# A change to a kernel

A Trainium2 kernel in Tile. Each change is traced through the code before it is run; then its result is given, and at the end why.

## The inputs

From the reference program:

~~~python
D_MODEL = 1024
BATCH = 1
SEQ = 1024
DEPTH = 1
GM_WIDTH = D_MODEL
GM_GROUPS = 8
GM_GROUP_DIM = GM_WIDTH // GM_GROUPS
GM_CHUNK = 128
SSM_D_INNER = 2 * D_MODEL
SSM_HEAD_DIM = 64
SSM_HEADS = SSM_D_INNER // SSM_HEAD_DIM
SSM_GROUPS = 8
SSM_HEADS_PER_GROUP = SSM_HEADS // SSM_GROUPS
SSM_STATE = 128
SSM_CONV = 4
SSM_CHUNK = 128
SSM_CONV_DIM = SSM_D_INNER + 2 * SSM_GROUPS * SSM_STATE
N_BRANCH = 2
SPLITS = (
    GM_WIDTH,
    2 * GM_WIDTH,
    3 * GM_WIDTH,
    3 * GM_WIDTH + SSM_D_INNER,
    3 * GM_WIDTH + SSM_D_INNER + SSM_CONV_DIM,
    3 * GM_WIDTH + SSM_D_INNER + SSM_CONV_DIM + SSM_HEADS,
    3 * GM_WIDTH + SSM_D_INNER + SSM_CONV_DIM + SSM_HEADS + D_MODEL,
)
N_IN = 3 * GM_WIDTH + SSM_D_INNER + SSM_CONV_DIM + SSM_HEADS + N_BRANCH * D_MODEL
EPS = 1e-6
kernel_name = "hybrid_gmlp_ssd_gated_merge"
_drawn_inputs = setup_inputs
def setup_inputs(seed: int = 0) -> dict:
    key = jax.random.key(seed)
    ks = jax.random.split(key, 24)
    nrm = jax.random.normal
    L, D = DEPTH, D_MODEL
    dt0 = jnp.exp(jax.random.uniform(ks[10], (L, SSM_HEADS), minval=np.log(1e-3), maxval=np.log(1e-1)))
    return {
        "x": nrm(ks[0], (BATCH, SEQ, D), jnp.float32),
        "c": nrm(ks[1], (BATCH, D), jnp.float32),
        "ada_w": nrm(ks[2], (L, D, 3 * D), jnp.float32) * D ** -0.5,
        "ada_b": 0.01 * nrm(ks[3], (L, 3 * D), jnp.float32),
        "norm_w": 1.0 + 0.1 * nrm(ks[4], (L, D), jnp.float32),
        "w_in": nrm(ks[5], (L, D, N_IN), jnp.float32) * D ** -0.5,
        "gm_ln_w": 1.0 + 0.1 * nrm(ks[6], (L, GM_WIDTH), jnp.float32),
        "gm_ln_b": 0.01 * nrm(ks[7], (L, GM_WIDTH), jnp.float32),
        "gm_ws": nrm(ks[8], (L, GM_GROUPS, GM_CHUNK, GM_CHUNK), jnp.float32) * GM_CHUNK ** -0.5,
        "gm_bs": 1.0 + 0.1 * nrm(ks[9], (L, GM_GROUPS, GM_CHUNK), jnp.float32),
        "conv_w": nrm(ks[11], (L, SSM_CONV, SSM_CONV_DIM), jnp.float32) * SSM_CONV ** -0.5,
        "conv_b": 0.01 * nrm(ks[12], (L, SSM_CONV_DIM), jnp.float32),
        "dt_bias": dt0 + jnp.log(-jnp.expm1(-dt0)),
        "a_log": jnp.log(jax.random.uniform(ks[13], (L, SSM_HEADS), minval=1.0, maxval=16.0)),
        "d_skip": 1.0 + 0.1 * nrm(ks[14], (L, SSM_HEADS), jnp.float32),
        "ssm_norm_w": 1.0 + 0.1 * nrm(ks[15], (L, SSM_D_INNER), jnp.float32),
        "w_proj_a": nrm(ks[16], (L, GM_WIDTH, D), jnp.float32) * GM_WIDTH ** -0.5,
        "w_proj_b": nrm(ks[17], (L, SSM_D_INNER, D), jnp.float32) * SSM_D_INNER ** -0.5,
        "w_out": nrm(ks[18], (L, D, D), jnp.float32) * D ** -0.5,
        "final_norm_w": 1.0 + 0.1 * nrm(ks[19], (D,), jnp.float32),
    }
def setup_inputs(seed=0):
    import zlib
    import numpy as np
    out = dict(_drawn_inputs(seed))
    spreads = {}
    factors = {'ada_b': 5.493,
     'gm_ln_w': 3.422,
     'gm_ln_b': 39.527,
     'conv_b': 24.003,
     'd_skip': 20.294,
     'gm_bs': 2.72}
    for name, (base, spread) in spreads.items():
        noise = np.random.default_rng([zlib.crc32(name.encode()), seed]).standard_normal(out[name].shape)
        drawn = base * np.exp(spread * noise) if base else spread * noise
        out[name] = __import__('jax').numpy.asarray(drawn.astype(out[name].dtype))
    for name, factor in factors.items():
        out[name] = (out[name] * factor).astype(out[name].dtype)
    return out
~~~

## The kernel

This version passes the check below. Parts that the changes do not touch are left out, as marked.

~~~python
from contextlib import ExitStack
import concourse.bass as bass
import concourse.tile as tile
from concourse import mybir
from concourse._compat import with_exitstack
from concourse.masks import make_identity
F32 = mybir.dt.float32
F32R = mybir.dt.float32r
I32 = mybir.dt.int32
AF = mybir.ActivationFunctionType
ALU = mybir.AluOpType
PSUM = bass.MemoryType.PSUM
DRAM = bass.MemoryType.DRAM
P = 128
D = 1024
S = 1024
KT = D // P
NCH = S // P
NG = 8
HPG = 4
# ... lines 21 to 35 left out
):
    nc = tc.nc
    V, A, G, PE = nc.vector, nc.scalar, nc.gpsimd, nc.tensor
# ... lines 39 to 45 left out
    acs_d = dt_([NG, 4, HPG, 256], "acs_d")
# ... lines 47 to 59 left out
    pin = tc.keep_in_program_order
    def mm(acc, l, r, first=True, last=True):
        pin(PE.matmul(acc, l, r, start=first, stop=last))
    def tp(dst, src, idn):
        pin(PE.transpose(dst, src, idn))
    def f32(t):
        return t.bitcast(F32)
# ... lines 67 to 106 left out
    BN = ("b11", "b21", "t2", "t1", "t3", "b22", "t4")
    bop = {}
    for nm in BN:
# ... lines 110 to 118 left out
    def last_split(nm):
        hi, lo, t = bop[nm][0][3], bop[nm][1][3], hfs[{"t1": (3, 0), "t2": (7, 1), "t3": (3, 1), "t4": (7, 0)}[nm]]
        pin(A.copy(hi, t))
        pin(V.tensor_sub(lo, t, f32(hi)))
# ... lines 123 to 127 left out
    with tc.tile_pool(name="p0", bufs=1, reuse_waits="tile") as p0:
# ... lines 129 to 150 left out
        at = 0
        for src, n in [(c, 8), (norm_w, 8), (ada_b, 24)]:
            load(pk[at : at + n, :], src[0].rearrange("(r q) -> r q", q=P))
            at += n
# ... lines 155 to 161 left out
        def load_w0(n):
            k = KS[n]
            raw = p0.tile([P, W0], F32, name=f"w0r{n}", tag="w0r", bufs=2)
            hi = p0.tile([P, W0], F32R, name=f"w0h{n}", tag="w0h", bufs=2)
            lo = p0.tile([P, W0], F32R, name=f"w0l{n}", tag="w0l", bufs=2)
            load(raw, w_in[k * P : (k + 1) * P, COL_DT : COL_DT + W0])
            wk[n] = (raw, hi, lo)
        def split_w0(n):
            raw, hi, lo = wk[n]
            pin(A.copy(hi, raw))
            pin(V.tensor_sub(lo, raw, f32(hi)))
# ... lines 173 to 181 left out
        at = 0
        for src, n in [(conv_b, 32), (ssm_norm_w, 16), (gm_ln_w, 8), (gm_ln_b, 8)]:
            load(pkb[at : at + n, 0], src[0].rearrange("(r q) -> r q", q=P))
            at += n
# ... lines 186 to 197 left out
        def matvec(n):
# ... lines 199 to 204 left out
            pin(V.tensor_copy(row, pm[:, 0:256]) if n == 0 else A.copy(row, pm[:, 0:256]))
# ... lines 206 to 240 left out
        def t_split(nm, k, t):
            hi, lo = bop[nm][0][k], bop[nm][1][k]
            A.copy(hi, t)
            V.tensor_sub(lo, t, f32(hi))
# ... lines 245 to 256 left out
        def t_parts(k):
            t_split("t3", k, hfs[k, 1])
            t_split("t4", k, hfs[k + 4, 0])
        def last_sums(step):
            b11, b12, b21, b22 = hfs[3, 0], hfs[3, 1], hfs.get((7, 0)), hfs.get((7, 1))
            if step == 0:
                V.tensor_sub(b11, b12, b11)
            elif step == 1:
                pin(V.tensor_sub(b12, b22, b12))
                pin(V.tensor_sub(b22, b22, b11))
                last_split("t1")
            else:
                pin(V.tensor_sub(b21, b21, b22))
        def first_products(n):
            raw, wh, wl = wk[n]
            for h in halves(n):
                hh, hl = hhs[n, h]
                for lw, r in ((wh, hh), (wl, hh), (wh, hl)):
                    for i, c0 in enumerate((0, 32, 160)):
                        mm(accs[i][h], lw[:, c0 : c0 + P], r, n == 0 and lw is wh and r is hh,
# ... lines 277 to 313 left out
            for t in range(4, NCH):
                normed(t, half, A if t > 5 else V)
        split_w0(1)
        def prepare(n):
            if n == 1:
                return {
                    9: lambda: (warm(6), transposes(0, 1), rows_of_h(0, 1), matvec(1), warm(5)),
                    12: lambda: (transposes(1, 1), modulation(1), rows_of_h(1, 1)),
                    18: lambda: (transposes(1, 0), rows_of_h(1, 0)),
                }
            a, b = halves(n)
            return {
                1: lambda: matvec(n),
                4: lambda: transposes(n, a),
                6: lambda: (modulation(n), rows_of_h(n, a)),
                15: lambda: (transposes(n, b), rows_of_h(n, b)),
            }
        def small_parameters():
            pp = ax("pp1")
            for i in range(2):
                tp(pp[:, i * P : (i + 1) * P], pkb[:, i], ident)
            for i in range(2):
                pin(V.tensor_copy((par2, cwt)[i], pp[:, i * P : (i + 1) * P]))
            for hh in range(2):
                part = slice(hh * HD, (hh + 1) * HD)
                pin(V.tensor_copy(dskt[part, :], dsk.rearrange("p (i h) -> p i h", h=2)[part, :, hh]))
        sums = {(6, 8): [(last_sums, 0)], (7, 2): [(last_sums, 1)], (7, 5): [(last_sums, 2)]}
        sums |= {(5, 7): [(t_first, 2)], (5, 13): [(t_second, 2)], (6, 2): [(t_third, 2)], (6, 5): [(t_parts, 2)]}
        for k in range(2):
            sums[2 * k + 1, 7] = [(t_first, k)]
            sums[2 * k + 1, 13] = [(t_second, k)]
            sums[2 * k + 2, 7] = [(t_third, k)]
            sums[2 * k + 2, 13] = [(t_parts, k)]
        for n in range(KT):
            todo = prepare(n + 1) if n + 1 < KT else {}
            for at, _ in enumerate(first_products(n), 1):
                if at == 1 and n + 2 < KT:
                    load_aw(n + 2)
                    load_w0(n + 2)
                if at == 1 and n == 1:
                    load(dtb, dt_bias.to_broadcast([P, NH]))
                    load(abc, a_log.to_broadcast([P, NH]))
                    load(dsk, d_skip.to_broadcast([P, NH]))
                if at in todo:
                    todo[at]()
                for f, kk in sums.get((n, at), ()):
                    f(kk)
                if at == 2 and 0 < n < KT - 1:
                    split_w0(n + 1)
                if n == 4 and at == 8:
                    small_parameters()
    wpool = tc.tile_pool(name="wpool", bufs=1, reuse_waits="tile")
    wp = wpool.__enter__()
    wspool = tc.tile_pool(name="wspool", bufs=1, reuse_waits="tile")
    wsp = wspool.__enter__()
    gmpool = tc.tile_pool(name="gmpool", bufs=1, side="right", reuse_waits="tile")
    gm = gmpool.__enter__()
    gxpool = tc.tile_pool(name="gxpool", bufs=1, side="right", reuse_waits="tile")
    gx = gxpool.__enter__()
    def first_gate(i):
        sg = wide(f"sg{i}")
        for h in range(2):
            pin(A.activation(sg[:, h * 512 : (h + 1) * 512], accs[i][h], AF.Tanh, scale=0.5))
        store(th_d[(i - 1) * P : i * P, :], sg)
    def first_dt():
        dtt = wide("dtt")[0:NH, :]
        for h in range(2):
            pin(V.tensor_copy(dtt[:, h * 512 : (h + 1) * 512], accs[0][h][0:NH, :]))
        store(dt_d, dtt)
    def bank(name):
        return psum.tile([P, 512], F32, name=name, tag="bk", bufs=8)
    tasks = []
    slot = [0]
    def later(delay, f, *a):
        tasks.append((slot[0] + delay, f, a))
    def run_tasks():
        slot[0] += 1
        due = [t for t in tasks if t[0] <= slot[0]]
        for t in due:
            tasks.remove(t)
# ... lines 394 to 404 stand in the diff
            a[nm] = t = wt(f"a{nm}{name}", "ws", 8, F32)
            load(t.rearrange("p (k c) -> p k c", k=4),
# ... lines 407 to 434 stand in the diff
            G.tensor_sub(s3, a["11"], s3)
            G.tensor_sub(s4, a["12"], s2)
            parts_of("p1", "p2", "p6", "p5", "p7", "p3", "p4")
        return ops
    def product(ps, l, bn, first=True):
        (lh, ll), (rh, rl) = l, bop[bn]
        for n, (lw, r) in enumerate(((lh, rh), (lh, rl), (ll, rh))):
            for k in range(4):
                pin(PE.matmul(ps, lw[:, k * P : (k + 1) * P], r[k], start=first and n + k == 0,
                              stop=n == 2 and k == 3, skip_group_check=not first))
        run_tasks()
    def pair(name, ops, done2, done1, after=None):
        keep = pin if after else lambda i: i
        after = after or (lambda n: None)
        def out(f, *a):
            with tc.high_priority():
                keep(f(*a))
        px = bank(f"x{name}")
        product(px, ops["p1"], "b11")
        c1 = first_c1 if name == "v0" else wide(f"c1{name}")
        out(A.copy, c1[:, 0:512], px)
        after(0)
        pz = bank(f"z{name}")
        product(pz, ops["p2"], "b21")
        out(V.tensor_add, c1[:, 0:512], c1[:, 0:512], pz)
        after(1)
        product(px, ops["p6"], "t2", False)
        out(A.copy, c1[:, 512:1024], px)
        after(2)
        py = bank(f"y{name}")
        product(py, ops["p5"], "t1")
        c2 = wide(f"c2{name}")
        out(A.copy, c2[:, 512:1024], py)
        after(3)
        product(px, ops["p7"], "t3", False)
        out(V.tensor_add, c2[:, 512:1024], c2[:, 512:1024], px)
        after(4)
        product(py, ops["p3"], "b22", False)
        out(V.tensor_add, c1[:, 512:1024], c1[:, 512:1024], py)
        done1(c1)
        product(px, ops["p4"], "t4", False)
        out(A.copy, c2[:, 0:512], px)
        done2(c2)
    bsb = gm.tile([P, D], F32, name="bsb", tag="bsb")
    first_c1 = gx.tile([P, S], F32, name="c1v0", tag="wst")
    wst = None
    bst = gx.tile([P, NCH, NG, 6], F32, name="bst", tag="bst")
    mv = gx.tile([P, NCH, 2], F32, name="mv", tag="mv")
    vr = gx.tile([P, 3, NCH], F32, name="vr", tag="vr")
    def dt_part1():
        dtt = wide("dtt2")[0:NH, :]
        load(dtt, dt_d)
        sm1 = wide("sm1").rearrange("p (a n) -> p a n", a=4)
        sm2 = wide("sm2").rearrange("p (a n) -> p a n", a=4)
        later(2, dt_part1a, dtt, sm1, sm2)
    def dt_part1a(dtt, sm1, sm2):
        v3 = lambda t: t.rearrange("p (a b) -> p a b", a=NCH)
        bc = lambda t: t.unsqueeze(1).to_broadcast([P, NCH, NH])
        n = NCH * NH
        e, q, pl, dtr = (sm1[:, i] for i in range(4))
        dth, adt = sm2[:, 0], sm2[:, 1]
        pt = bank("pdtt")
        for ch in range(NCH):
            tp(pt[:, ch * NH : (ch + 1) * NH], dtt[:, ch * P : (ch + 1) * P], ident[0:NH, 0:NH])
        V.tensor_tensor(v3(dtr), v3(pt[:, 0:n]), bc(dtb), op=ALU.add)
        V.scalar_tensor_tensor(e, dtr, -1.0, dtr, op0=ALU.mult, op1=ALU.max)
        A.activation(e, e, AF.Exp, scale=-1.0)
        later(2, dt_part1b, e, q, pl, dtr, dth, adt)
    def dt_part1b(e, q, pl, dtr, dth, adt):
        V.tensor_scalar_add(q, e, 2.0)
        V.reciprocal(q, q)
        V.tensor_mul(e, e, q)
        V.tensor_mul(q, e, e)
        V.tensor_scalar_mul(pl, q, 1.0 / 19)
        later(2, dt_part1c, e, q, pl, dtr, dth, adt, (17, 15, 13, 11))
    def dt_part1c(e, q, pl, dtr, dth, adt, ms):
        for m in ms:
            V.scalar_tensor_tensor(pl, pl, 1.0 / m, q, op0=ALU.add, op1=ALU.mult)
        if ms[-1] == 11:
            later(2, dt_part1c, e, q, pl, dtr, dth, adt, (9, 7, 5, 3))
# ... lines 515 to 519 left out
        V.scalar_tensor_tensor(pl, pl, 1.0, e, op0=ALU.add, op1=ALU.mult)
        V.tensor_scalar(dtr, dtr, 0.0, 0.5, op0=ALU.max, op1=ALU.mult)
# ... lines 522 to 538 left out
    def dt_part3():
# ... lines 540 to 546 left out
        for g in range(NG):
            store(acs_d[g].rearrange("s h t -> h s t"),
                  act[HPG * g : HPG * (g + 1), :].rearrange("h (s t) -> h s t", s=4))
# ... lines 550 to 603 left out
    WB = {"p5": 0, "p7": 1, "p6": 2, "p3": 3, "p4": 4}
# ... lines 605 to 611 left out
    def wb_parts(i, name, at, n, t):
        hl = pre.tile([P, n, 2, P], F32R, name=f"{name}{i}", tag=name)
        A.copy(hl[:, :, 0], t)
        later(1, wb_low, i, hl, at, n, t)
    def wb_low(i, hl, at, n, t):
        k, j = quarters[i]
        V.tensor_sub(hl[:, :, 1], t, f32(hl[:, :, 0]))
        store(wb_d[k][:, at : at + n, :, j * P : (j + 1) * P], f32(hl))
# ... lines 620 to 624 left out
    def wb_sums(i):
        raw = wbr.pop(i)
# ... lines 627 to 640 left out
    def v_natural(g, cv, vn, q):
# ... lines 642 to 647 left out
        A.copy(vn[:, q * 512 : (q + 1) * 512], pt)
# ... lines 649 to 663 left out
    def mix(g):
        vn = vns.pop(g)
# ... lines 666 to 669 left out
            for i in range(4):
                ch = 4 * q + i
                mm(pm[:, i * P : (i + 1) * P], vn[:, ch * P : (ch + 1) * P], wst[:, g, :])
            V.scalar_tensor_tensor(
                ya[:, q * 512 : (q + 1) * 512].rearrange("p (a b) -> p a b", a=4),
                pm.rearrange("p (a b) -> p a b", a=4), lnw[:, g : g + 1],
                bsb[:, gs].unsqueeze(1).to_broadcast([P, 4, P]), op0=ALU.mult, op1=ALU.add)
        vns[g] = ya
    def zg_done(g):
        def done(cz):
            th = wide(f"tz{g}")
            A.activation(th, cz, AF.Tanh, scale=0.5)
            V.scalar_tensor_tensor(cz, th, 1.0, cz, op0=ALU.add, op1=ALU.mult)
            V.scalar_tensor_tensor(vns[g], cz, 0.5, vns[g], op0=ALU.mult, op1=ALU.mult)
        return done
    def u_done(g):
        def done(cu):
            A.activation(cu, cu, AF.Gelu_apprx_tanh)
            G.tensor_mul(cu, cu, vns[g])
            store(ya_d[g], cu)
        return done
    def conv_done(i, g, r):
        def done(cc):
            ac = wide(f"ac{i}")
            A.activation(ac, cc, AF.Identity, scale=conv_wt[:, 3, i : i + 1], bias=conv_bt[:, i : i + 1])
            for s in (1, 2, 3):
                V.scalar_tensor_tensor(ac[:, s:], cc[:, : S - s], conv_wt[:, 3 - s, i : i + 1], ac[:, s:],
                                       op0=ALU.mult, op1=ALU.add)
            A.activation(ac, ac, AF.Silu)
            store(s_d[g][:, :, r, :], ac.rearrange("p (s t) -> p s t", s=4))
        return done
    def z_done(g, j):
        def done(cz):
            A.activation(cz, cz, AF.Silu)
            store(s_d[g][:, :, 4 + j, :], cz.rearrange("p (s t) -> p s t", s=4))
        return done
    def gate_done(i):
        def done(cg):
            A.activation(cg, cg, AF.Tanh, scale=0.5)
            store(th_d[i * P : (i + 1) * P, :], cg)
        return done
    def gcol(i):
        return (COL_GA if i < 8 else COL_GB) + (i % 8) * P
    jobs = []
    for g in range(0, NG, 2):
        jobs.append((f"v{g}", COL_V + g * P, COL_V + (g + 1) * P, v_done(g), v_done(g + 1), None))
    convs = []
    for g in range(NG):
        convs.append((f"cb{g}", COL_XBC + (24 + g) * P, COL_XBC + (16 + g) * P,
                      conv_done(24 + g, g, 0), conv_done(16 + g, g, 1), None))
        convs.append((f"x{g}", COL_XBC + 2 * g * P, COL_XBC + (2 * g + 1) * P,
                      conv_done(2 * g, g, 2), conv_done(2 * g + 1, g, 3), None))
    light = []
    for g in range(NG):
        light.append((f"z{g}", COL_Z + 2 * g * P, COL_Z + (2 * g + 1) * P, z_done(g, 0), z_done(g, 1), None))
    gpairs = []
    for i in range(2, 16, 2):
        gpairs.append((f"g{i}", gcol(i), gcol(i + 1), gate_done(i), gate_done(i + 1), None))
    for g in range(NG):
        jobs.append(convs.pop(0))
        jobs.append((f"uz{g}", COL_ZG + g * P, COL_U + g * P, zg_done(g), u_done(g), g))
    light = [p for q in zip(light, gpairs[:5] + [None] * 3) for p in q if p]
    n_l = len(light)
    while convs or light:
        if convs:
            jobs.append(convs.pop(0))
        take = 2 if len(light) > len(convs) else 1
        for _ in range(take if convs or len(light) < 3 else len(light)):
            if light:
                jobs.append(light.pop(0))
    tail = gpairs[5:]
    def fac(t, g, s):
        return t.rearrange("p (c h) -> p c h", h=NH)[:, 2 * s : 2 * s + 2, HPG * g : HPG * (g + 1)]
    NSET = 5
    nstep, nst = [0], [0]
    class Group:
        def __init__(self, g):
            self.g, self.pre, self.st, self.yz, self.y = g, {}, None, {}, {}
        def fetch(self, s):
            g, nm = self.g, f"{self.g}_{s}"
# ... lines 750 to 759 stand in the diff
            else:
                ea = turn(ea_r, f"ea{nm}", F32).rearrange("p (j t) -> p j t", j=2)
            self.pre[s] = (sl, dcy, ea)
        def decay(self, s):
            g = self.g
            sl, dcy, ea = self.pre[s]
            for hh in range(2):
                A.activation(ea[hh * HD : (hh + 1) * HD],
                             dcy.rearrange("p (j e) i l -> p e j (i l)", e=2)[hh * HD : (hh + 1) * HD, hh], AF.Exp)
            d8 = dcy.rearrange("p h i l -> p (h i) l")
            G.affine_select(out=d8, in_=d8, compare_op=ALU.is_ge, fill=-1e30, base=0,
                            pattern=[[0, 2 * HPG], [1, P]], channel_multiplier=-1)
            sub = fac(nacs, g, s)
            for i in range(2):
                for h in range(HPG):
                    A.activation(dcy[:, h, i, :], dcy[:, h, i, :], AF.Exp, bias=sub[:, i, h : h + 1])
        def prep(self, s):
            g, nm = self.g, f"{self.g}_{s}"
            sl, dcy, ea = self.pre[s]
            px, pc = bank(f"px{nm}"), bank(f"pc{nm}")
            for i in range(2):
                tsl = slice(i * P, (i + 1) * P)
                mm(pc[:, i * P : (i + 1) * P], sl[:, 1, tsl], sl[:, 0, tsl])
                tp(pc[:, 256 + i * P : 256 + (i + 1) * P], sl[:, 1, tsl], ident)
                tp(px[:, i * 256 : i * 256 + P], sl[:, 2, tsl], ident)
                tp(px[:, i * 256 + P : i * 256 + 256], sl[:, 3, tsl], ident)
            x4 = px.rearrange("p (i h w) -> p i h w", i=2, h=HPG)
            xs = []
            for v, f in (("xd", dthq), ("xe", dde)):
                t = p2x.tile([P, 512], F32, name=f"{v}{nm}", tag=v, bufs=3)
                V.tensor_tensor(t.rearrange("p (i h w) -> p i h w", i=2, h=HPG), x4,
                                fac(f, g, s).unsqueeze(3).to_broadcast([P, 2, HPG, HD]), op=ALU.mult)
                xs.append(t)
            d3 = dcy.rearrange("p h i l -> p h (i l)")
            V.tensor_tensor(d3, d3, pc[:, 0:256].unsqueeze(1).to_broadcast([P, HPG, 256]), op=ALU.mult)
            bn = p2x.tile([P, 256], F32, name=f"bn{nm}", tag="bn", bufs=3)
            A.copy(bn, pc[:, 256:512])
            self.pre[s] = (sl, dcy, bn, xs[0], xs[1], ea)
        def front(self, s):
            g, nm = self.g, f"{self.g}_{s}"
            sl, dcy, bn, xd, xe, ea = self.pre[s]
            v3 = lambda t: t.rearrange("p (h w) -> p h w", h=HPG)
            yi = bank(f"yi{nm}")
            for i in range(2):
                for h in range(HPG):
                    j, hh = h // 2, h % 2
                    mm(yi[hh * HD : (hh + 1) * HD, j * 256 + i * P : j * 256 + (i + 1) * P],
                       xd[:, i * 256 + h * HD : i * 256 + (h + 1) * HD], dcy[:, h, i, :])
            sp = bank(f"sp{nm}")
            self.y[s] = yi
            self.sts = [self.st]
            for i in range(2 if s < NCH // 2 - 1 else 1):
                mm(sp[:, i * 256 : (i + 1) * 256], bn[:, i * P : (i + 1) * P], xe[:, i * 256 : (i + 1) * 256])
            for i in range(2 if s < NCH // 2 - 1 else 1):
                pool, tag, b = st_r[nst[0] % 4 if nst[0] % 4 < 3 else 2]
                nst[0] += 1
                s2 = pool.tile([P, 512 if pool is hp else 256], F32, name=f"st{nm}_{i}", tag=tag, bufs=b)[:, 0:256]
                if self.st is None:
                    V.tensor_copy(s2, sp[:, 0:256])
                else:
                    G.tensor_mul(v3(s2), v3(self.st),
                                 fac(cd, g, s)[:, i].unsqueeze(2).to_broadcast([P, HPG, HD]))
                    V.tensor_add(s2, s2, sp[:, i * 256 : (i + 1) * 256])
                self.st = s2
                self.sts.append(s2)
        def back(self, s):
            sl = self.pre[s][0]
            yn = bank(f"yn{self.g}_{s}")
            for i in range(2):
                if self.sts[i] is not None:
                    for j in range(2):
                        mm(yn[:, j * 256 + i * P : j * 256 + (i + 1) * P], self.sts[i][:, j * P : (j + 1) * P],
                           sl[:, 0, i * P : (i + 1) * P])
            self.evacuate(s, self.y.pop(s), yn)
            if s % 2:
                self.post(s // 2)
        def evacuate(self, s, yi, yn):
            g, nm = self.g, f"{self.g}_{s}"
            sl, ea = self.pre[s][0], self.pre[s][5]
            if s % 2 == 0:
                self.yz[s // 2] = p2r.tile([P, 2, 512], F32, name=f"yz{nm}", tag="w4", bufs=4)
            yz = self.yz[s // 2][:, :, (s % 2) * 256 : (s % 2 + 1) * 256]
            y1 = turn(y1_r, f"y1{nm}", F32).rearrange("p (j t) -> p j t", j=2)
            for j in range(2):
                V.scalar_tensor_tensor(y1[:, j], sl[:, 2 + j], dskt[:, 2 * g + j : 2 * g + j + 1],
# ... lines 845 to 849 left out
            G.tensor_mul(yz, y1, sl[:, 4:6])
# ... lines 851 to 862 left out
        def squares(self, yz, sq, keep=lambda i: i):
            for j in range(2):
                keep(A.activation(sq[j], yz[:, j], AF.Square))
            keep(G.tensor_add(sq[0], sq[0], sq[1]))
# ... lines 867 to 886 left out
    rows_bank = [bank]
    order = [(2 * r + j, s) for r in range(NG // 2) for s in range(4) for j in range(2)]
    done_f, done_d = [0], [0]
    def fetch(n):
        while done_f[0] < min(n, len(order)):
            g, s = order[done_f[0]]
            groups[g].fetch(s)
            done_f[0] += 1
    def decays(n):
        while done_d[0] < min(n, len(order)):
            g, s = order[done_d[0]]
            groups[g].decay(s)
            done_d[0] += 1
    def start_ssd():
        fetch(2)
        for n in range(2):
            later(3, decays, n + 1)
            g, s = order[n]
            later(12 + n, groups[g].prep, s)
    def stats():
        v_stats()
        mix_load(0)
    later(216, dt_part1)
    later(9, mix_weights)
    for i in range(4):
        later(145 + 14 * i, gate_part, [2 * i, 2 * i + 1])
    yas, was, war, ya_raw, ya_tags = [], {}, {}, {}, {}
    room = [f"{nm}{v}{k}" for nm in BN for v in "hl" for k in range(4)]
    def take(name, tag=None, dt=F32R):
        return hp.tile([P, 512], dt, name=name, tag=tag or room.pop(0))
    def ring(n):
        return [room.pop(0) for _ in range(n)], [0]
    def turn(r, name, dt=F32R):
        tags, at = r
        at[0] += 1
        return take(name, tags[(at[0] - 1) % len(tags)], dt)
    def ya_load(k):
        ya_tags[k] = tags = [room.pop(0) for _ in range(4)]
        yh, yl = ([take(f"y{v}{k}{i}", tags[2 * n + i]) for i in range(2)] for n, v in enumerate("hl"))
        for i in range(2):
            load(f32(yl[i]), ya_d[k][:, i * 512 : (i + 1) * 512])
        ya_raw[k] = yh, yl
    def ya_operand(k):
        yh, yl = ya_raw[k]
        for i in range(2):
            pin(A.copy(yh[i], f32(yl[i])))
            pin(V.tensor_sub(yl[i], f32(yl[i]), f32(yh[i])))
        yas.append((yh, yl))
    war_r, wah_r, wal_r = [], [], []
    def wa_load(dd):
        war[dd] = []
        for i in range(2):
            wr = turn(war_r[0], f"wa{dd}_{i}", F32)
            load(wr.rearrange("p (k c) -> p k c", k=4),
                 w_proj_a[i * 512 : (i + 1) * 512, dd * P : (dd + 1) * P].rearrange("(k p) c -> p k c", p=P))
            war[dd].append(wr)
    def wa_block(dd):
        was[dd] = []
        for i, wr in enumerate(war.pop(dd)):
            wh, wl = turn(wah_r[0], f"wah{dd}_{i}"), turn(wal_r[0], f"wal{dd}_{i}")
            A.copy(wh, wr)
            V.tensor_sub(wl, wr, f32(wh))
            was[dd].append((wh, wl))
    def beside(n):
        if n == 0:
            ya_load(0)
            ya_load(1)
        elif n == 1:
            for r, c in ((war_r, 2), (wah_r, 2), (wal_r, 2)):
                r.append(ring(c))
            wa_load(0)
            more = [room.pop(0) for _ in range(2)]
            room.extend(more)
        elif n < 5:
            ya_load(2 * n - 2)
            ya_load(2 * n - 1)
        if n == 4:
            for k in range(2):
                ya_operand(k)
            wa_block(0)
# ... lines 967 to 973 stand in the diff
    ps0.__exit__(None, None, None)
    ps1 = tc.tile_pool(name="ps1", bufs=1, space=PSUM, reuse_waits="tile")
    psum = ps1.__enter__()
    p2r = None
    for n, (name, _, _, d1, d2, g) in enumerate(todo):
        if n == 4:
            later(5, stats)
        if n == NPRE:
            gxpool.__exit__(None, None, None)
            prepool = tc.tile_pool(name="prepool", bufs=1, side="right", reuse_waits="tile")
            pre = prepool.__enter__()
            wb_load(0)
            for i in range(len(quarters)):
                later(2 + 40 * i // 10, wb_quarter, i)
        if n == len(jobs):
            while tasks:
                run_tasks()
            prepool.__exit__(None, None, None)
            gmpool.__exit__(None, None, None)
            w4pool.__exit__(None, None, None)
# ... lines 994 to 1000 stand in the diff
            p2xpool = tc.tile_pool(name="p2x", bufs=1, side="right", reuse_waits="tile")
            p2x = p2xpool.__enter__()
            start_ssd()
        if g is not None:
            later(1, mix, g)
            if g + 1 < NG:
                later(7, mix_load, g + 1)
# ... lines 1008 to 1015 stand in the diff
    def proj_a():
        for dd in range(KT):
            if dd + 2 < KT:
                wa_load(dd + 2)
            ths, pms = [], []
            for h in range(2):
                th = turn(tha_r, f"tha{dd}_{h}", F32)
                load(th, th_d[dd * P : (dd + 1) * P, h * 512 : (h + 1) * 512])
                ths.append(th)
                pms.append(bank(f"pma{dd}_{h}"))
            for k in range(KT):
                wh, wl = was[dd][k // 4]
                yh, yl = yas[k]
                ks = slice(k % 4 * P, (k % 4 + 1) * P)
                for n, (lw, r) in enumerate(((wh, yh), (wh, yl), (wl, yh))):
                    for h in range(2):
                        mm(pms[h], lw[:, ks], r[h], k + n == 0, k == KT - 1 and n == 2)
                    yield
                if k == 1 and dd + 1 < KT:
                    wa_block(dd + 1)
            keep = pin if dd == KT - 1 else lambda i: i
            for h in range(2):
                keep(V.scalar_tensor_tensor(ths[h], ths[h], 1.0, pms[h], op0=ALU.add, op1=ALU.mult))
            for h in range(2):
                keep(nc.scalar.dma_start(mt_d[dd][:, h * 512 : (h + 1) * 512], ths[h]))
    for r in (war_r, wah_r, wal_r):
        r[0][0].extend(room.pop(0) for _ in range(2))
    tha_r, ea_r, y1_r, ym_r = (ring(c) for c in (4, 3, 2, 2))
    st_r = [(hp, room.pop(0), 1), (p2x, "st", 1), (p2q, "st", 2)]
    fetch(4)
    wa_load(1)
    fetch(5)
    while tasks:
        run_tasks()
    for k in (6, 7):
        ya_operand(k)
    decays(3)
    for f, t in held:
        f(t)
    decays(4)
    fill = proj_a()
    left = [3 * KT * KT]
    def draw(n):
        for _ in range(n):
            left[0] -= next(fill, 1) is None
    def item(f, s):
        with tc.high_priority():
            f(s)
        run_tasks()
    def step(n, *fs):
        for f in fs:
            item(getattr(groups[order[n][0]], f), order[n][1])
    for n in range(2):
        step(n, "front")
        draw(10)
    for n in range(len(order)):
        if n > 1:
            step(n, "front")
            draw(10 if n == 2 else 4 + n % 2)
        step(n, "back")
        if n + 2 < len(order):
            step(n + 2, "prep")
        fetch(n + 6)
        decays(n + 4)
    while tasks:
        draw(2)
        run_tasks()
    room.extend(ea_r[0] + [st_r[0][1]])
    room.extend(tag for k in range(KT - 2) for tag in ya_tags[k])
    draw(left[0] - 5)
    def banks(name, c):
        return [psb.tile([P, 512], F32, name=f"{name}{j}", tag=f"b{c}{j}") for j in range(4)]
    big_r = [0]
    def big(name, dt=F32):
        pool, tag, b = ((p2r, "dcy", 2), (p2q, "dcy", 3), (p2q, "dcy", 3), (p2q, "dcy", 3), (p2r, "w4", 4),
                        (p2r, "w4", 4), (p2r, "dcy", 2), (p2r, "w4", 4), (p2r, "w4", 4))[big_r[0] % 9]
        big_r[0] += 1
        return pool.tile([P, S], dt, name=name, tag=tag, bufs=b)
    tags_of = {}
    def slot_tile(name, dt=F32):
        tag = room.pop(0)
# ... lines 1097 to 1099 left out
    def give(name):
        room.append(tags_of.pop(name))
    n_gate = [0]
    def gate_slot(name):
        n_gate[0] += 1
        pool, tag, b = ((p2x, "xd", 3), (p2x, "xe", 3), (p2r, "ea", 2), (p2x, "xd", 3), (p2x, "xe", 3), (p2x, "xd", 3),
                        (p2x, "xe", 3), (p2r, "ea", 2))[n_gate[0] % 8]
# ... lines 1107 to 1109 left out
    rb_r, bh_r, bl_r = (([first[n]] + [rest.pop(0) for _ in range(c)], [0]) for n, c in enumerate((3, 4, 4)))
# ... lines 1111 to 1121 left out
    units = [(nm, k) for nm in ("p1", "p2", "p5", "p3", "p6", "p7", "p4") for k in range(KT)]
    aops, bops, raws = {}, {}, {}
    fresh = {"p1": (0, 0), "p2": (KT, 0), "p5": (0, 1), "p3": (KT, 1)}
    def loads(u):
        nm, k = units[u]
        if nm in fresh:
# ... lines 1128 to 1130 left out
        if nm in WB:
            load(f32(t), wb_d[k][:, WB[nm]])
        else:
            raws[u] = raw = gate_slot(f"{nm}r{k}")
            n = k if nm == "p1" else KT + k
            load(raw, w_proj_b[n * P : (n + 1) * P, 0:512])
    def operands(u):
        nm, k = units[u]
        if nm in fresh:
            n, h = fresh[nm]
            y_norm(n + k, h)
        b11, b12 = yt[k, 0], yt.get((k, 1))
        b21, b22 = yt.get((KT + k, 0)), yt.get((KT + k, 1))
        t = {"p1": b11, "p2": b21, "p5": b12, "p3": b22, "p6": b12, "p7": b11, "p4": b21}[nm]
        if nm == "p5":
            V.tensor_sub(b12, b12, b11)
        elif nm == "p6":
            V.tensor_sub(b12, b22, b12)
            give(f"yn{KT + k}_1")
        elif nm == "p7":
            V.tensor_sub(b11, b12, b11)
        hi, lo = turn(bh_r, f"{nm}bh{k}"), turn(bl_r, f"{nm}bl{k}")
        keep = pin if u < 4 else lambda i: i
        keep(A.copy(hi, t))
        keep(V.tensor_sub(lo, t, f32(hi)))
        bops[u] = hi, lo
        if nm not in WB:
            a, raw = aops[u], raws.pop(u)
            keep(A.copy(a[:, 0], raw))
            keep(V.tensor_sub(a[:, 1], raw, f32(a[:, 0])))
        if nm == "p6":
            V.tensor_sub(b21, b21, b12)
        elif nm == "p7":
            give(f"yn{k}_0")
            give(f"yn{k}_1")
        elif nm == "p4":
            give(f"yn{KT + k}_0")
    def multiply(u, ps):
        nm, k = units[u]
        first = nm in ("p1", "p2", "p5")
        a, (bh, bl) = aops.pop(u), bops.pop(u)
# ... lines 1172 to 1185 left out
    def m_slot(name):
        if m_sl:
            if not places:
                pool, b = m_sl.pop(0)
                t = pool.tile([P, 3, 512], F32R, name=f"m{name}", tag="sl", bufs=b)
                places.extend(t[:, i] for i in range(3))
            return places.pop(0)
        return places.pop(0) if places else slot_tile(name, F32R)
    m_sl = [(p2r, 2), (p2q, 3), (p2q, 3), (p2q, 3), (p2r, 2)]
    GATES = {"p5": (0, 0), "p6": (0, 1), "p7": (4, 1), "p4": (4, 0)}
    def merged(b, h, c, name):
        th, ma = gates.pop((b, h))
        V.scalar_tensor_tensor(th, th, 1.0, c, op0=ALU.add, op1=ALU.mult)
        V.tensor_add(th, th, ma)
        hi, lo = m_slot(f"mh{b}_{h}"), m_slot(f"ml{b}_{h}")
        if name:
            give(name)
        A.copy(hi, th)
        V.tensor_sub(lo, th, f32(hi))
        mhl[b, h] = hi, lo
# ... lines 1206 to 1228 left out
    def wo_parts(k):
        for hi, lo in wor[k]:
            A.copy(hi, f32(lo))
            V.tensor_sub(lo, f32(lo), f32(hi))
        wo[k] = wor.pop(k)
    psx = psy = None
    sums, more = [], []
    for u, (nm, k) in enumerate(units):
        if k == 0:
            if nm == "p1":
# ... lines 1239 to 1241 left out
            elif nm == "p5":
                psy = banks(f"y{nm}", "y")
            elif nm == "p6":
                room.extend(rb_r[0])
            ps = psy if nm in ("p2", "p5", "p3") else psx
        multiply(u, ps)
        ahead(u)
        if nm == "p1" and k in (4, 5):
# ... lines 1250 to 1252 left out
        if nm in ("p7", "p4") and k % 2 == 0:
            n = k // 2 + (4 if nm == "p4" else 0)
# ... lines 1255 to 1257 left out
        if nm == "p4" and k % 2 and wor:
            wo_parts(next(iter(wor)))
        if k % 2 and more and nm not in ("p2", "p5"):
            merged(*more.pop(0))
        if k == KT - 1:
            for j in range(4):
                with tc.high_priority():
                    if nm == "p1":
                        t = slot_tile(f"c11_{j}")
                        A.copy(t, psx[j])
                        more.append((j, 0, t, f"c11_{j}"))
                    elif nm == "p2":
                        V.tensor_add(more[j][2], more[j][2], psy[j])
                    elif nm in ("p5", "p3"):
                        t = slot_tile(f"{nm}_{j}")
                        A.copy(t, psy[j])
                        sums.append(t)
                    elif nm == "p6":
                        V.tensor_add(sums[4 + j], sums[4 + j], psx[j])
                        more.append((j, 1, sums[4 + j], f"p3_{j}"))
                    elif nm == "p7":
                        V.tensor_add(sums[j], sums[j], psx[j])
                        more.append((4 + j, 1, sums[j], f"p5_{j}"))
                    elif nm == "p4":
# ... lines 1282 to 1308 left out
    def ask_x(t):
        xrs[t] = p2q.tile([P, S], F32, name=f"xr{t}", tag="dcy", bufs=3)
# ... lines 1311 to 1314 left out
    fnw = p2r.tile([P, D], F32, name="fnw", tag="w4", bufs=4)
# ... lines 1316 to 1321 left out
    for n, t in enumerate(tiles):
        tsl = slice(t * P, (t + 1) * P)
        xr = xrs.pop(t)
        if n + 2 < NCH:
            ask_x(tiles[n + 2])
        r = p2r.tile([P, S], F32, name=f"r{t}", tag="dcy", bufs=2)
# ... lines 1328 to 1364 left out
def kernel(**inputs):
# ... lines 1366 to 1372 left out
    for name in _INS:
        a = _np.ascontiguousarray(inputs[name])
        arrays[f"in_{name}_dram"] = a
        args.append(nc.dram_tensor(f"in_{name}_dram", a.shape, _mybir.dt.from_np(a.dtype), kind="ExternalInput").ap())
    for i, (shape, dtype) in enumerate(_OUTS):
        dt = _mybir.dt.from_np(_np.dtype(dtype))
        args.append(nc.dram_tensor(f"out_{i}_dram", shape, dt, kind="ExternalOutput").ap())
# ... lines 1380 to 1384 left out
~~~

## The check

Each version is built for the chip and then run in the instruction-level simulator with its race detector on. The run must end, and the outputs must be finite and agree with the reference within bounds. A version can fail by a data race, a semaphore race, a deadlock, NaN or inf, wrong values, a read of memory that it has not written, or a refusal by the build. The simulator fills memory that was never written with NaN and refuses most reads of bytes that still belong to an earlier tile. Tile gives a tile its slot at its first write; tiles of one tag take their slots in the order in which the code first writes them, while other ready work may be reordered; a deadlock over slots is found when the kernel is built.

## Change 1, to the kernel above

~~~diff
--- before.py
+++ after.py
@@ -394,11 +394,6 @@
             t[1](*t[2])
     def wt(name, tag, bufs, dt=F32R):
         return (wsp if tag == "ws" else wp).tile([P, 512], dt, name=name, tag=tag, bufs=bufs)
-    def split(name, t, keep):
-        hi, lo = wt(f"{name}h", "wh", 8), wt(f"{name}l", "wl", 8)
-        keep(A.copy(hi, t))
-        keep(V.tensor_sub(lo, t, f32(hi)))
-        return hi, lo
     def pair_weights(name, c1, c2, pinned=False):
         a = {}
         for nm, col, k0 in (("11", c1, 0), ("21", c2, 0), ("22", c2, 4), ("12", c1, 4)):
@@ -407,28 +402,41 @@
                  w_in[k0 * P : (k0 + 4) * P, col : col + P].rearrange("(k p) c -> p k c", p=P))
         s1, s2, s4 = (wt(f"s{i}{name}", "ws", 8, F32) for i in (1, 2, 4))
         s3 = a["21"]
-        parts = {"p1": a["11"], "p6": s2, "p7": s3, "p5": s1, "p4": a["22"], "p2": a["12"], "p3": s4}
+        parts = {"p1": a["11"], "p2": a["12"], "p6": s2, "p5": s1, "p7": s3, "p3": s4, "p4": a["22"]}
         ops = {}
         def parts_of(*nms):
             for nm in nms:
-                ops[nm] = split(f"{nm}{name}", parts[nm], pin if pinned else lambda i: i)
+                if nm not in ops:
+                    ops[nm] = wt(f"{nm}{name}h", "wh", 8), wt(f"{nm}{name}l", "wl", 8)
+                (hi, lo), t, keep = ops[nm], parts[nm], pin if pinned else lambda i: i
+                keep(A.copy(hi, t))
+                keep(V.tensor_sub(lo, t, f32(hi)))
         if pinned:
             V.tensor_add(s1, s3, a["22"])
             V.tensor_sub(s2, s1, a["11"])
+            for nm in parts:
+                ops[nm] = wt(f"{nm}{name}h", "wh", 8), wt(f"{nm}{name}l", "wl", 8)
             parts_of("p1", "p2")
             last_split("t2")
             parts_of("p6")
             first_gate(2)
-            parts_of("p5")
-            last_split("t3")
-            pin(V.tensor_sub(s3, a["11"], s3))
-            parts_of("p7")
             first_gate(1)
-            pin(V.tensor_sub(s4, a["12"], s2))
-            parts_of("p3")
-            last_split("t4")
-            parts_of("p4")
             first_dt()
+            def stage(n):
+                if n == 0:
+                    parts_of("p5")
+                    last_split("t3")
+                elif n == 1:
+                    pin(V.tensor_sub(s3, a["11"], s3))
+                    parts_of("p7")
+                elif n == 2:
+                    pin(V.tensor_sub(s4, a["12"], s2))
+                    parts_of("p3")
+                elif n == 3:
+                    last_split("t4")
+                    parts_of("p4")
+                    seconds.append(pair_weights(*todo[1][:3]))
+            ops["after"] = stage
         else:
             G.tensor_add(s1, s3, a["22"])
             G.tensor_sub(s2, s1, a["11"])
@@ -750,10 +758,13 @@
             n = nstep[0] % NSET
             nstep[0] += 1
             pool, b = (p2r, 2) if n < 2 else (p2q, NSET - 2)
-            dcy = pool.tile([P, HPG, 2, P], F32, name=f"dcy{nm}", tag="dcy", bufs=b)
+            at = nstep[0] - 1
+            dcy = (early[1][at].rearrange("p (h i l) -> p h i l", h=HPG, i=2) if at < 2 else
+                   pool.tile([P, HPG, 2, P], F32, name=f"dcy{nm}", tag="dcy", bufs=b))
             load(dcy.rearrange("p h i l -> p (h i l)"),
                  acs_d[g, s].rearrange("h t -> (h t)").unsqueeze(0).to_broadcast([P, HPG * 256]))
-            sl = pool.tile([P, 6, 256], F32, name=f"sl{nm}", tag="sl", bufs=b)
+            sl = (early[0][at].rearrange("p (r t) -> p r t", r=6) if at < 2 else
+                  pool.tile([P, 6, 256], F32, name=f"sl{nm}", tag="sl", bufs=b))
             load(sl, s_d[g][:, s])
             if n < 2:
                 ea = p2r.tile([P, 2, 256], F32, name=f"ea{nm}", tag="ea", bufs=2)
@@ -967,7 +978,7 @@
             for k in range(2, 6):
                 ya_operand(k)
     todo = jobs + tail
-    held = []
+    held, seconds = [], []
     NPRE = 22
     pre = None
     ops = pair_weights(*todo[0][:3], pinned=True)
@@ -994,7 +1005,9 @@
             p2rpool = tc.tile_pool(name="p2r", bufs=1, side="right", reuse_waits="tile")
             p2r = p2rpool.__enter__()
             w4[:] = [p2r, 4]
-        if n + 1 < len(todo):
+            early = [[p2r.tile([P, w], F32, name=f"{t}{m}", tag=t, bufs=2) for m in range(2)]
+                     for t, w in (("sl", 6 * 256), ("dcy", HPG * 256))]
+        if 0 < n < len(todo) - 1:
             nxt = pair_weights(*todo[n + 1][:3])
         if n + 2 == len(todo):
             wspool.__exit__(None, None, None)
@@ -1008,8 +1021,8 @@
         if n + 1 == len(todo):
             pair(name, ops, lambda t: held.append((d2, t)), lambda t: held.append((d1, t)), beside)
         else:
-            pair(name, ops, d2, d1)
-        ops = nxt
+            pair(name, ops, d2, d1, ops.get("after"))
+        ops = nxt if n else seconds.pop()
     wpool.__exit__(None, None, None)
     p2qpool = tc.tile_pool(name="p2q", bufs=1, side="right", reuse_waits="tile")
     p2q = p2qpool.__enter__()
~~~

### Trace

1. The hunks, in order.
 - `split` is removed. `parts_of` now creates the `wh`/`wl` tiles if they are absent, then writes them.
 - In the pinned branch, all seven hi/lo tiles are named first. p1, p2, t2 and p6 are split, then `first_gate(2)`, `first_gate(1)` and `first_dt()` run. The remaining work moves into `stage(0..3)`, and stage 3 also calls `pair_weights` for `todo[1]`.
 - `fetch` takes `sl` and `dcy` from `early` for steps 0 and 1.
 - `seconds` is a new list.
 - `early` is created with p2r: tags `sl` and `dcy`, two tiles each. The n = 0 call of `pair_weights` is dropped from the loop.
 - `pair` receives `ops.get("after")`, and `ops` comes from `seconds.pop()` at n = 0.

2. Python names. `seconds` and `todo` are bound before `ops = pair_weights(*todo[0][:3], pinned=True)`, and `stage` runs later still, inside `pair`. At n = 0, `0 < n` is false, so `nxt` is unset, but `ops = nxt if n else seconds.pop()` does not read it. Stage 3 appends exactly once. `after(4)` calls `stage(4)`, which matches no branch. At n = 1 the loop makes the weights of job 2, and so on to n = len-2. At the last n the stale `nxt` is harmless. The key `"after"` in `ops` is never iterated over. Every trip has its operand.

3. Is each operand of the first pair written before its product?
 - p1 uses p1 and b11. p2 uses p2 and b21. p6 uses p6 and t2, and t2's last part is split up front.
 - `after(0)` writes p5 and t3[3]. `after(1)` writes s3 and p7. `after(2)` writes s4 and p3, and then product p5 has already been issued.
 - Exact order: x/p1, after 0, z/p2, after 1, p6, after 2, p5, after 3, p7, after 4, p3, p4. p5 comes after stage 0. p7 needs stage 1 and t3 from stage 0. p3 needs stage 2. p4 and t4 need stage 3, which runs before p7.
 
 The item above that put p5's issue before stage 2 reads loosely; the order is stage 2, then p5. All operands precede their readers.

4. Values in place. s3 is `a["21"]`; `V.tensor_add(s1, s3, a["22"])` reads it before stage 1 overwrites it with a11 - a21. s2 is s1 - a11, computed before. s4 = a12 - s2 in stage 2, after p6 was split from s2, and s2 is not changed. p1 was split from a11, and a11 is not written. The seven formulas match the old ones.

5. Slots of `wh`/`wl`, bufs 8. The names are made in the order of `parts`, now p1, p2, p6, p5, p7, p3, p4. The writes come in the same order: p1, p2, p6, then stages p5, p7, p3, p4. That is seven of eight slots. The second pair's p1 takes the eighth, and its p2 needs the first pair's p1 released, whose last reader is product p1, already traced. All seven first-pair tiles are written before the second pair's first write, since `parts_of("p4")` precedes `seconds.append(...)`. No cycle forms.

6. Slots of `ws`, bufs 8. The first pair has a11, a21, a22, a12, s1, s2 and s4, which is seven. s4 is first written in stage 2. Had the second pair been called before stage 2, its loads would have come ahead of s4. It is called in stage 3, so its first load takes slot eight and the others wait on releases. a11's last reader is the s3 subtraction of stage 1, and a22's is p4's split, just before. All are traced earlier.

7. Can the pins cycle? With `after` given, `keep = pin` covers the evacuations. On ScalarE: p1, p2, t2[3], p6 copies, the gates, the c1 copy of px (needs product p1), p5 and t3 copies, p7 copy, c1 upper copy (needs p6), p3 copy, c2 copy (needs p5, whose weights come earlier), t4 and p4 copies. On VectorE the add of pz sits between stage 0 and stage 1 and waits only for p2. Each waiting item depends on a product whose weights stand ahead of it. On TensorE, p6 writes px after its c1 copy, which is also earlier. No back edge exists.

8. PSUM. `ps0.__exit__` follows the pinned call. Do any `accs` reads fall after it? `first_gate(2)`, `first_gate(1)` and `first_dt()` all run inside that call, before the stages. The stages touch only SBUF: `hfs`, `bop` and weights. The accumulator banks are therefore read before `bank("xv0")` is traced. px is stopped, copied, and restarted with p6 by `start`, as each product's n + k = 0 demands.

9. Late `hfs` reads. t3 reads `hfs[3, 1]` after first_c1 is written, and t4 reads `hfs[7, 0]` after c2v0 may be. Could a wide tile take their bytes or wait on them? The definition of `hfs` and of `wide` is left out. If they share a ring, a live tile keeps its slot until its traced readers end, and sg2, sg1 and dtt each release after a store that waits on nothing later. Even one free slot would circulate, and c2v0 would take a slot freed by a store. c1v0 is in `gx`. Nothing printed fails.

10. `early`. Widths are 6 * 256 = 1536 and 4 * 256 = 1024 elements. The rearranges give [P, 6, 256] and [P, 4, 2, 128], the old shapes. `at = nstep[0] - 1` is read after the increment, so it is 0 and 1 for the first two fetches. Step 5 has n = 0 but at = 5, so it takes a fresh p2r tile with bufs 2 and waits for the first one's readers. The tiles are first written by `load` in the order sl/dcy 0, then 1, before any later tile of either tag. Every byte read is loaded.

11. Space. `gpairs` has 7 entries, so `tail` has 2 and `n == len(jobs)` is the same iteration as `n + 2 == len(todo)`. The p2r tags and their bufs are unchanged. The `sl` and `dcy` tags (12 and 8 KiB) are named some lines earlier, while wspool is still open. prepool, gmpool and w4pool have just closed. The total cannot be formed from the printed lines.

12. Weighing. No certain fault appears. The riskiest new access is the second pair's fill of `ws`/`wh` from stage 3, closed by `parts_of("p4")` standing before `seconds.append(...)`. Residual risk lies in the p2r space while wspool is open and in the unseen home of `hfs`. The forecast is that the version passes.

Verdict before the run: it passes the check (chance of passing: 77 in 100).

### Result

The version passed the check.

## Why change 1 passed

A near version deadlocked:

~~~text
DeadlockException: Deadlock detected!
  line 1386, in kernel: with _tile.TileContext(nc, schedule_with_timeline_sim=True) as tc:
~~~

From that version to this one (the hunks that bear on the fault; 3 others are left out):

~~~diff
--- before.py
+++ after.py
@@ -408,18 +403,26 @@
         s1, s2, s4 = (wt(f"s{i}{name}", "ws", 8, F32) for i in (1, 2, 4))
         s3 = a["21"]
-        parts = {"p1": a["11"], "p6": s2, "p7": s3, "p5": s1, "p4": a["22"], "p2": a["12"], "p3": s4}
+        parts = {"p1": a["11"], "p2": a["12"], "p6": s2, "p5": s1, "p7": s3, "p3": s4, "p4": a["22"]}
         ops = {}
         def parts_of(*nms):
             for nm in nms:
-                ops[nm] = split(f"{nm}{name}", parts[nm], pin if pinned else lambda i: i)
+                if nm not in ops:
+                    ops[nm] = wt(f"{nm}{name}h", "wh", 8), wt(f"{nm}{name}l", "wl", 8)
+                (hi, lo), t, keep = ops[nm], parts[nm], pin if pinned else lambda i: i
+                keep(A.copy(hi, t))
+                keep(V.tensor_sub(lo, t, f32(hi)))
         if pinned:
             V.tensor_add(s1, s3, a["22"])
             V.tensor_sub(s2, s1, a["11"])
+            for nm in parts:
+                ops[nm] = wt(f"{nm}{name}h", "wh", 8), wt(f"{nm}{name}l", "wl", 8)
             parts_of("p1", "p2")
             last_split("t2")
             parts_of("p6")
+            first_gate(2)
+            first_gate(1)
+            first_dt()
             def stage(n):
                 if n == 0:
-                    first_gate(2)
                     parts_of("p5")
                     last_split("t3")
@@ -427,12 +430,11 @@
                     pin(V.tensor_sub(s3, a["11"], s3))
                     parts_of("p7")
-                    first_gate(1)
                 elif n == 2:
                     pin(V.tensor_sub(s4, a["12"], s2))
                     parts_of("p3")
-                    first_dt()
                 elif n == 3:
                     last_split("t4")
                     parts_of("p4")
+                    seconds.append(pair_weights(*todo[1][:3]))
             ops["after"] = stage
         else:
@@ -1001,5 +1006,7 @@
             p2r = p2rpool.__enter__()
             w4[:] = [p2r, 4]
-        if n + 1 < len(todo):
+            early = [[p2r.tile([P, w], F32, name=f"{t}{m}", tag=t, bufs=2) for m in range(2)]
+                     for t, w in (("sl", 6 * 256), ("dcy", HPG * 256))]
+        if 0 < n < len(todo) - 1:
             nxt = pair_weights(*todo[n + 1][:3])
         if n + 2 == len(todo):
@@ -1016,5 +1023,5 @@
         else:
             pair(name, ops, d2, d1, ops.get("after"))
-        ops = nxt
+        ops = nxt if n else seconds.pop()
     wpool.__exit__(None, None, None)
     p2qpool = tc.tile_pool(name="p2q", bufs=1, side="right", reuse_waits="tile")
~~~

The riskiest point is where the second pair's weights are traced. Tiles of one tag are first written in code order, and `ws` and `wh` have eight slots each.

In this version `seconds.append(pair_weights(*todo[1][:3]))` follows `parts_of("p4")`. All seven `ws` and all seven `wh` tiles of the first pair therefore come first.

The near version made them in the loop under `if n + 1 < len(todo):`, before `pair` ran any stage. Its `ws` order was six first-pair tiles, seven second-pair tiles, then s4. Before s4 only a11, a21 and s1 can be freed: a12 and s2 wait for `V.tensor_sub(s4, a["12"], s2)`, and a22 waits for the p4 split pinned after it. Eight slots plus three releases give 11 of the 13 tiles ahead of s4. That is a cycle by the slot rule. The `wh` order already blocks the first pair's p5: all seven second-pair tiles come before it, and their splits need `ws` tiles that wait on slots which only that p5 split and later stages free.

The near version also read `accs` in stages, after `ps0.__exit__`, pinned behind reads of new banks. Whether this is another cycle depends on the bank mapping, which is not printed. `Deadlock detected!` names no pair, so which cycle was met is not shown. Now `first_gate(2)`, `first_gate(1)` and `first_dt()` precede every stage.

On a chip. No chip run of this version is shown, and a pass in the simulator leaves that open.

The trace in hindsight. The forecast was right. Steps 5 and 6 decided it, with step 8 closing the accumulator reads; their counts of seven tiles in eight slots hold.

Step 3 is false in "then product p5 has already been issued": `after(2)` runs before `product(py, ops["p5"], "t1")`. The same step then gives the right order.

Step 7 is false in "waits only for p2": `V.tensor_add(c1[:, 0:512], c1[:, 0:512], pz)` also needs ScalarE's earlier copy into c1. That copy waits for product p1, so no cycle follows.

Step 8 is false in "restarted with p6 by `start`". The call is `product(px, ops["p6"], "t2", False)`, so `start=first and n + k == 0` is false, and p6 adds onto the p1 sum kept in px. The change leaves these calls as they were, so the forecast does not depend on it.

Step 9 rested on the left-out `hfs` and `wide`, and step 11 on an unformed space total. The passing run settles both doubts for the build and the simulator.

To carry over. When weight preparation is split into stages inside a product sequence, write out the first-write order per tag and count which releases can happen before each late tile. Check also that old PSUM accumulators are read before pinned work needs the new banks.
